# Larger expert slot capacity, and a reworked two-block down projection in the routed-expert loop

A Trainium2 kernel in raw Bass, reviewed for correctness before it was run.

## The reference

~~~python
import functools
import jax
import jax.numpy as jnp
from jax import lax
import numpy as np
D_MODEL = 1024
BATCH = 1
SEQ = 1024
DEPTH = 1
DEC_BATCH = 8
DEC_SEQ = 8
PAST_LEN = 8192
PAGE_SIZE = 128
N_Q_HEADS = 8
N_KV_HEADS = 2
HEAD_DIM = 64
GQA_GROUP = N_Q_HEADS // N_KV_HEADS
ATT_WIDTH = N_Q_HEADS * HEAD_DIM
KV_WIDTH = N_KV_HEADS * HEAD_DIM
WINDOW = 128
ROPE_THETA = 500000.0
ROT_DIM = HEAD_DIM // 4
POOL_WINDOWS = (2, 4, 8, 16)
POOL_GROUPS = 4
POOL_WIDTH = D_MODEL - ATT_WIDTH
POOL_GROUP_DIM = POOL_WIDTH // POOL_GROUPS
POOL_STATE = 15
MIX_WIDTH = ATT_WIDTH + POOL_WIDTH
IN_WIDTH = ATT_WIDTH + 2 * KV_WIDTH + POOL_WIDTH
N_EXPERTS = 64
TOP_K = 8
N_EXPERT_GROUPS = 8
TOPK_GROUPS = 4
D_EXPERT = 256
D_SHARED = 256
ROUTED_SCALE = 2.5
EXPERT_BLOCK = 128
PLE_DIM = 256
EPS = 1e-6
kernel_name = 'hymba_swa_sink_pool_moe_ple_step'
def rmsnorm(x, g):
    xf = x.astype(jnp.float32)
    y = xf * lax.rsqrt(jnp.mean(xf * xf, axis=-1, keepdims=True) + EPS)
    return (y * g.astype(jnp.float32)).astype(x.dtype)
def swiglu(x, w_gate, w_up, w_down):
    return (jax.nn.silu(x @ w_gate) * (x @ w_up)) @ w_down
def partial_rope(x, pos):
    half = ROT_DIM // 2
    inv = ROPE_THETA ** (-jnp.arange(half, dtype=jnp.float32) * 2.0 / ROT_DIM)
    ang = pos.astype(jnp.float32)[:, None] * inv[None, :]
    cos = jnp.cos(ang)[:, None, :]
    sin = jnp.sin(ang)[:, None, :]
    xr = x[..., :ROT_DIM].astype(jnp.float32)
    x1, x2 = xr[..., :half], xr[..., half:]
    rot = jnp.concatenate([x1 * cos - x2 * sin, x2 * cos + x1 * sin], axis=-1)
    return jnp.concatenate([rot.astype(x.dtype), x[..., ROT_DIM:]], axis=-1)
def sink_attention(q, k, v, mask, sinks):
    s = jnp.einsum('...qhgd,...khd->...hgqk', q.astype(jnp.float32), k.astype(jnp.float32)) * (HEAD_DIM ** -0.5)
    s = jnp.where(mask[..., None, None, :, :], s, -jnp.inf)
    sink = sinks.astype(jnp.float32).reshape(N_KV_HEADS, GQA_GROUP)[:, :, None, None]
    m = jnp.maximum(jnp.max(s, axis=-1, keepdims=True), sink)
    e = jnp.exp(s - m)
    p = e / (jnp.sum(e, axis=-1, keepdims=True) + jnp.exp(sink - m))
    o = jnp.einsum('...hgqk,...khd->...qhgd', p, v.astype(jnp.float32))
    return o.astype(q.dtype)
def attend_prompt(q, k, v, sinks):
    B, S = q.shape[:2]
    nb = S // WINDOW
    qb = q.reshape(B, nb, WINDOW, N_KV_HEADS, GQA_GROUP, HEAD_DIM)
    kb = k.reshape(B, nb, WINDOW, N_KV_HEADS, HEAD_DIM)
    vb = v.reshape(B, nb, WINDOW, N_KV_HEADS, HEAD_DIM)
    kk = jnp.concatenate([jnp.concatenate([jnp.zeros_like(kb[:, :1]), kb[:, :-1]], axis=1), kb], axis=2)
    vv = jnp.concatenate([jnp.concatenate([jnp.zeros_like(vb[:, :1]), vb[:, :-1]], axis=1), vb], axis=2)
    qpos = jnp.arange(S, dtype=jnp.int32).reshape(nb, WINDOW)
    kpos = qpos[:, :1] - WINDOW + jnp.arange(2 * WINDOW, dtype=jnp.int32)[None, :]
    diff = qpos[:, :, None] - kpos[:, None, :]
    mask = (diff >= 0) & (diff <= WINDOW) & (kpos[:, None, :] >= 0)
    o = sink_attention(qb, kk, vv, mask, sinks)
    return o.reshape(B, S, ATT_WIDTH), k[:, -WINDOW:], v[:, -WINDOW:]
def attend_sample(q, k, v, sinks, k_cache, v_cache, q_pos):
    B, S = q.shape[:2]
    C = k_cache.shape[1]
    kk = jnp.concatenate([k_cache.astype(k.dtype), k], axis=1)
    vv = jnp.concatenate([v_cache.astype(v.dtype), v], axis=1)
    kpos = jnp.concatenate([q_pos[0] - C + jnp.arange(C, dtype=jnp.int32), q_pos])
    diff = q_pos[:, None] - kpos[None, :]
    mask = (diff >= 0) & (diff <= WINDOW) & (kpos[None, :] >= 0)
    o = sink_attention(q, kk, vv, mask, sinks)
    return o.reshape(B, S, ATT_WIDTH), kk[:, -C:], vv[:, -C:]
def pool_mix(u_ext, q_pos, w_pool, pool_scale):
    B, n = u_ext.shape[0], q_pos.shape[0]
    f = u_ext.astype(jnp.float32)
    cs = jnp.concatenate([jnp.zeros_like(f[:, :1]), jnp.cumsum(f, axis=1)], axis=1)
    hi = cs[:, POOL_STATE + 1:]
    parts = []
    for g, w in enumerate(POOL_WINDOWS):
        c0, c1 = g * POOL_GROUP_DIM, (g + 1) * POOL_GROUP_DIM
        lo = cs[:, POOL_STATE + 1 - w:POOL_STATE + 1 - w + n, c0:c1]
        count = jnp.minimum(q_pos + 1, w).astype(jnp.float32)[:, None]
        parts.append((hi[..., c0:c1] - lo) / count)
    d = (jnp.concatenate(parts, axis=-1) - f[:, POOL_STATE:]).reshape(B, n, POOL_GROUPS, POOL_GROUP_DIM)
    y = jnp.einsum('bsgc,gcd->bsgd', d, w_pool.astype(jnp.float32)).reshape(B, n, POOL_WIDTH)
    return (y * pool_scale.astype(jnp.float32)).astype(u_ext.dtype)
def routed_experts(xf, idx, wts, w_gate, w_up, w_down):
    T, D = xf.shape
    A = T * TOP_K
    n_blocks = -(-A // EXPERT_BLOCK) + N_EXPERTS
    flat_e = idx.reshape(A).astype(jnp.int32)
    flat_tok = jnp.repeat(jnp.arange(T, dtype=jnp.int32), TOP_K)
    flat_w = wts.reshape(A)
    order = jnp.argsort(flat_e)
    e_sorted = flat_e[order]
    counts = jnp.bincount(flat_e, length=N_EXPERTS).astype(jnp.int32)
    padded = (counts + EXPERT_BLOCK - 1) // EXPERT_BLOCK * EXPERT_BLOCK
    pad_end = jnp.cumsum(padded)
    pad_start = pad_end - padded
    start = jnp.cumsum(counts) - counts
    dest = pad_start[e_sorted] + jnp.arange(A, dtype=jnp.int32) - start[e_sorted]
    slots = n_blocks * EXPERT_BLOCK
    slot_tok = jnp.full((slots,), T, jnp.int32).at[dest].set(flat_tok[order])
    slot_w = jnp.zeros((slots,), xf.dtype).at[dest].set(flat_w[order])
    block_start = jnp.arange(n_blocks, dtype=jnp.int32) * EXPERT_BLOCK
    block_e = jnp.minimum(jnp.searchsorted(pad_end, block_start, side='right'), N_EXPERTS - 1)
    x_pad = jnp.concatenate([xf, jnp.zeros((1, D), xf.dtype)], axis=0)
    def body(acc, blk):
        tok, w, e = blk
        xb = x_pad[tok]
        yb = swiglu(xb, w_gate[e], w_up[e], w_down[e]) * w[:, None]
        return acc.at[tok].add(yb), None
    acc, _ = lax.scan(body, jnp.zeros((T + 1, D), xf.dtype),
                      (slot_tok.reshape(n_blocks, EXPERT_BLOCK), slot_w.reshape(n_blocks, EXPERT_BLOCK), block_e))
    return acc[:T]
def moe_ffn(x, w_router, router_bias, w_exp_gate, w_exp_up, w_exp_down, w_sh_gate, w_sh_up, w_sh_down):
    B, S, D = x.shape
    xf = x.reshape(B * S, D)
    T = xf.shape[0]
    scores = jax.nn.sigmoid(xf.astype(jnp.float32) @ w_router.astype(jnp.float32))
    biased = scores + router_bias.astype(jnp.float32)
    grp_score = jnp.sum(lax.top_k(biased.reshape(T, N_EXPERT_GROUPS, -1), 2)[0], axis=-1)
    _, top_g = lax.top_k(grp_score, TOPK_GROUPS)
    gmask = jnp.any(top_g[..., None] == jnp.arange(N_EXPERT_GROUPS)[None, None, :], axis=1)
    emask = jnp.repeat(gmask, N_EXPERTS // N_EXPERT_GROUPS, axis=1)
    _, idx = lax.top_k(jnp.where(emask, biased, -jnp.inf), TOP_K)
    sel = jnp.take_along_axis(scores, idx, axis=1)
    wts = (sel / jnp.sum(sel, axis=-1, keepdims=True) * ROUTED_SCALE).astype(xf.dtype)
    routed = routed_experts(xf, idx, wts, w_exp_gate, w_exp_up, w_exp_down)
    shared = swiglu(xf, w_sh_gate, w_sh_up, w_sh_down)
    return (routed + shared).reshape(B, S, D)
def decoder_layer(h, p_i, q_pos, attend, pool_prefix, g_mix, w_in, w_pool, pool_scale, g_att_out, g_pool_out,
                  w_out, g_ffn, w_router, router_bias, w_exp_gate, w_exp_up, w_exp_down, w_sh_gate, w_sh_up,
                  w_sh_down, g_ple, w_ple_gate, w_ple_proj):
    B, S, _ = h.shape
    z = rmsnorm(h, g_mix) @ w_in
    q = z[..., :ATT_WIDTH].reshape(B, S, N_Q_HEADS, HEAD_DIM)
    k = z[..., ATT_WIDTH:ATT_WIDTH + KV_WIDTH].reshape(B, S, N_KV_HEADS, HEAD_DIM)
    v = z[..., ATT_WIDTH + KV_WIDTH:ATT_WIDTH + 2 * KV_WIDTH].reshape(B, S, N_KV_HEADS, HEAD_DIM)
    u = z[..., ATT_WIDTH + 2 * KV_WIDTH:]
    q = partial_rope(q, q_pos).reshape(B, S, N_KV_HEADS, GQA_GROUP, HEAD_DIM)
    k = partial_rope(k, q_pos)
    o_att, k_state, v_state = attend(q, k, v)
    u_ext = jnp.concatenate([pool_prefix.astype(u.dtype), u], axis=1)
    o_pool = pool_mix(u_ext, q_pos, w_pool, pool_scale)
    mixed = jnp.concatenate([rmsnorm(o_att, g_att_out), rmsnorm(o_pool, g_pool_out)], axis=-1)
    h = h + mixed @ w_out
    h = h + moe_ffn(rmsnorm(h, g_ffn), w_router, router_bias, w_exp_gate, w_exp_up, w_exp_down,
                    w_sh_gate, w_sh_up, w_sh_down)
    h = h + (p_i.astype(h.dtype) @ w_ple_proj) * jax.nn.sigmoid(rmsnorm(h, g_ple) @ w_ple_gate)
    return h, k_state, v_state, u_ext[:, -POOL_STATE:]
def setup_inputs(seed: int = 0) -> dict:
    key = jax.random.key(seed)
    ks = jax.random.split(key, 32)
    def nrm(k, shape, scale):
        return jax.random.normal(k, shape, jnp.float32) * scale
    win = min(WINDOW, PAST_LEN)
    L = DEPTH
    return {
        'x_prompt': nrm(ks[0], (BATCH, SEQ, D_MODEL), 1.0),
        'x_sample': nrm(ks[1], (DEC_BATCH, DEC_SEQ, D_MODEL), 1.0),
        'cache_k': nrm(ks[2], (L, DEC_BATCH, win, N_KV_HEADS, HEAD_DIM), 1.0),
        'cache_v': nrm(ks[3], (L, DEC_BATCH, win, N_KV_HEADS, HEAD_DIM), 1.0),
        'state_pool': nrm(ks[4], (L, DEC_BATCH, POOL_STATE, POOL_WIDTH), 1.0),
        'p_prompt': nrm(ks[5], (L, BATCH, SEQ, PLE_DIM), 1.0),
        'p_sample': nrm(ks[6], (L, DEC_BATCH, DEC_SEQ, PLE_DIM), 1.0),
        'g_mix': 1.0 + nrm(ks[7], (L, D_MODEL), 0.02),
        'w_in': nrm(ks[8], (L, D_MODEL, IN_WIDTH), D_MODEL ** -0.5),
        'attn_sinks': nrm(ks[9], (L, N_Q_HEADS), 1.0),
        'w_pool': nrm(ks[10], (L, POOL_GROUPS, POOL_GROUP_DIM, POOL_GROUP_DIM), POOL_GROUP_DIM ** -0.5),
        'pool_scale': 1.0 + nrm(ks[11], (L, POOL_WIDTH), 0.1),
        'g_att_out': 1.0 + nrm(ks[12], (L, ATT_WIDTH), 0.02),
        'g_pool_out': 1.0 + nrm(ks[13], (L, POOL_WIDTH), 0.02),
        'w_out': nrm(ks[14], (L, MIX_WIDTH, D_MODEL), MIX_WIDTH ** -0.5),
        'g_ffn': 1.0 + nrm(ks[15], (L, D_MODEL), 0.02),
        'w_router': nrm(ks[16], (L, D_MODEL, N_EXPERTS), D_MODEL ** -0.5),
        'router_bias': nrm(ks[17], (L, N_EXPERTS), 0.01),
        'w_exp_gate': nrm(ks[18], (L, N_EXPERTS, D_MODEL, D_EXPERT), D_MODEL ** -0.5),
        'w_exp_up': nrm(ks[19], (L, N_EXPERTS, D_MODEL, D_EXPERT), D_MODEL ** -0.5),
        'w_exp_down': nrm(ks[20], (L, N_EXPERTS, D_EXPERT, D_MODEL), D_EXPERT ** -0.5),
        'w_sh_gate': nrm(ks[21], (L, D_MODEL, D_SHARED), D_MODEL ** -0.5),
        'w_sh_up': nrm(ks[22], (L, D_MODEL, D_SHARED), D_MODEL ** -0.5),
        'w_sh_down': nrm(ks[23], (L, D_SHARED, D_MODEL), D_SHARED ** -0.5),
        'g_ple': 1.0 + nrm(ks[24], (L, D_MODEL), 0.02),
        'w_ple_gate': nrm(ks[25], (L, D_MODEL, D_MODEL), D_MODEL ** -0.5),
        'w_ple_proj': nrm(ks[26], (L, PLE_DIM, D_MODEL), PLE_DIM ** -0.5),
        'g_final': 1.0 + nrm(ks[27], (D_MODEL,), 0.02),
    }
def reference(x_prompt, x_sample, cache_k, cache_v, state_pool, p_prompt, p_sample, g_mix, w_in, attn_sinks,
              w_pool, pool_scale, g_att_out, g_pool_out, w_out, g_ffn, w_router, router_bias, w_exp_gate,
              w_exp_up, w_exp_down, w_sh_gate, w_sh_up, w_sh_down, g_ple, w_ple_gate, w_ple_proj, g_final):
    hp, hs = x_prompt, x_sample
    kp, vp, pp, ksl, vsl, psl = [], [], [], [], [], []
    pos_p = jnp.arange(x_prompt.shape[1], dtype=jnp.int32)
    pos_s = PAST_LEN + jnp.arange(x_sample.shape[1], dtype=jnp.int32)
    for i in range(DEPTH):
        lw = (g_mix[i], w_in[i], w_pool[i], pool_scale[i], g_att_out[i], g_pool_out[i], w_out[i], g_ffn[i],
              w_router[i], router_bias[i], w_exp_gate[i], w_exp_up[i], w_exp_down[i], w_sh_gate[i], w_sh_up[i],
              w_sh_down[i], g_ple[i], w_ple_gate[i], w_ple_proj[i])
        att_p = functools.partial(attend_prompt, sinks=attn_sinks[i])
        prefix_p = jnp.zeros((hp.shape[0], POOL_STATE, POOL_WIDTH), hp.dtype)
        hp, k1, v1, s1 = decoder_layer(hp, p_prompt[i], pos_p, att_p, prefix_p, *lw)
        att_s = functools.partial(attend_sample, sinks=attn_sinks[i], k_cache=cache_k[i], v_cache=cache_v[i],
                                  q_pos=pos_s)
        hs, k2, v2, s2 = decoder_layer(hs, p_sample[i], pos_s, att_s, state_pool[i], *lw)
        kp.append(k1)
        vp.append(v1)
        pp.append(s1)
        ksl.append(k2)
        vsl.append(v2)
        psl.append(s2)
    y_prompt = rmsnorm(hp, g_final)
    y_sample = rmsnorm(hs, g_final)
    return (y_prompt, y_sample, jnp.stack(kp), jnp.stack(vp), jnp.stack(pp), jnp.stack(ksl), jnp.stack(vsl), jnp.stack(psl))
_drawn_inputs = setup_inputs
def setup_inputs(seed=0):
    import zlib
    import numpy as np
    out = dict(_drawn_inputs(seed))
    spreads = {}
    factors = {'g_ple': 154.406, 'g_final': 30.096}
    for name, (base, spread) in spreads.items():
        noise = np.random.default_rng([zlib.crc32(name.encode()), seed]).standard_normal(out[name].shape)
        drawn = base * np.exp(spread * noise) if base else spread * noise
        out[name] = jnp.asarray(drawn.astype(out[name].dtype))
    for name, factor in factors.items():
        out[name] = (out[name] * factor).astype(out[name].dtype)
    return out
~~~

## The kernel before

This version passed the check below.

Parts that the change does not touch are left out, as marked.

~~~python
from contextlib import ExitStack
import numpy as np
import concourse.bass as bass
from concourse import mybir
F32 = mybir.dt.float32
F32R = mybir.dt.float32r
BF16 = mybir.dt.bfloat16
I32 = mybir.dt.int32
U32 = mybir.dt.uint32
ALU = mybir.AluOpType
ACT = mybir.ActivationFunctionType
AX = mybir.AxisListType
P = 128
D = 1024
SEQ = 1024
PROMPT_TILES = SEQ // P
SEQS = 8
STEPS = 8
NS = SEQS * STEPS
TILES = PROMPT_TILES + 1
SAMPLE = PROMPT_TILES
LAST_PROMPT = PROMPT_TILES - 1
PAST = 8192
HEADS, KV_HEADS, HD = 8, 2, 64
GROUP = HEADS // KV_HEADS
ATT = HEADS * HD
KV = KV_HEADS * HD
POOL = D - ATT
IN_W = ATT + 2 * KV + POOL
K0, V0, U0 = ATT, ATT + KV, ATT + 2 * KV
WINDOW = 128
HALF = HD // 8
THETA = 500000.0
POOL_WINDOWS = (2, 4, 8, 16)
PG = len(POOL_WINDOWS)
PREFIX = 15
KC = D // P
E = 64
EG = 8
TOP = 8
TOP_GROUPS = 4
FE = 256
FC = FE // P
ROUTED_SCALE = 2.5
PLE = 256
EPS = 1e-6
SCALE = HD ** -0.5
NEG = -1e30
CAP = 140
ROUNDS = -(-(SEQ + NS) // CAP)
BLK = (P, CAP - P)
OVER_ROW = E * CAP
SPARE_ROW = OVER_ROW + (SEQ + NS) * TOP
Y_ROWS = SPARE_ROW + CAP
def after(eng, sem, value):
    if not (isinstance(value, int) and value <= 0):
        eng.wait_ge(sem, value)
def pool_after(pool, passed, sem, value):
    after(pool, sem, value)
    pool.sem_inc(passed, 1)
class Chain:
    def __init__(self, eng, sem):
        self.eng, self.sem, self.n = eng, sem, 0
    def did(self, ins):
        ins.then_inc(self.sem, 1)
        self.n += 1
    def wait(self):
        self.eng.wait_ge(self.sem, self.n)
    def clear(self):
        self.wait()
        self.eng.sem_clear(self.sem)
        self.n = 0
def rstd(own, pool, dst, src, width, half, ready):
    own.did(pool.tensor_scalar(dst, src, 1.0 / width, EPS, ALU.mult, ALU.add))
    own.wait()
    pool.tensor_tensor(dst, dst, half, ALU.pow).then_inc(ready, 1)
def build(nc, a, o, c):
    rows_dram = nc.dram_tensor("rows_dram", (TILES * P, D), F32, kind="Internal").ap()
    y_dram = nc.dram_tensor("y_dram", (Y_ROWS, D), F32, kind="Internal").ap()
    o_dram = nc.dram_tensor("o_dram", (4, P, HD), F32, kind="Internal").ap()
    with ExitStack() as ctx:
        def sb(name, shape, dt=F32):
            return ctx.enter_context(nc.sbuf_tensor(name, shape, dt))
        keep = dict(
            resid=sb("resid", [P, TILES, D]),
            ident=sb("ident", [P, P]),
            w_big=sb("w_big", [P, KC * IN_W]),
            raw_g=sb("raw_g", [P, KC, FE]), raw_u=sb("raw_u", [P, KC, FE]), raw_d=sb("raw_d", [P, FC, D]),
            place=sb("place", [P, E + 3, TILES]),
            **{n: ctx.enter_context(nc.semaphore(n)) for n in ("g_ld", "u_ld", "d_ld", "router_ld", "output_ld", "passed")},
        )
        mixer(nc, a, o, c, keep, o_dram)
        keep |= dict(
            w8=sb("w8", [P, TILES, TOP]),
            slots=sb("slots", [P, TILES * TOP], I32),
            rounds=sb("rounds", [1, 1], I32),
            y_row=sb("y_row", [1, ROUNDS * E], I32),
            fill=sb("fill", [1, ROUNDS * E], I32),
        )
        with ExitStack() as split:
            for m in "gud":
                for part in ("hi", "lo"):
                    name = f"{part}_{m}"
                    keep[name] = split.enter_context(nc.sbuf_tensor(name, keep[f"raw_{m}"].shape, F32R))
                    keep[f"{part}_set_{m}"] = ctx.enter_context(nc.semaphore(f"{part}_set_{m}"))
            router(nc, a, c, keep, rows_dram, y_dram)
            experts(nc, a, c, keep, rows_dram, y_dram)
        output(nc, a, o, keep, y_dram)
def router_weights(a, c, keep):
    parts = (("s_gate", KC * FE, a["w_sh_gate"][0].rearrange("(p k) f -> p k f", k=KC), dict(k=KC)),
             ("s_up", KC * FE, a["w_sh_up"][0].rearrange("(p k) f -> p k f", k=KC), dict(k=KC)),
             ("s_down", FC * D, a["w_sh_down"][0].rearrange("(f p) d -> p f d", p=P), dict(k=FC)),
             ("g_ffn", D, a["g_ffn"][0:1, :].broadcast_to([P, D]), None),
             ("w_r", KC * E, a["w_router"][0].rearrange("(p k) e -> p k e", k=KC), dict(k=KC)),
             ("bias", E, a["router_bias"][0:1, :].broadcast_to([P, E]), None),
             ("iota_e", E, c["iota_e"], None), ("tri_f", P, c["tri"], None), ("valid", TILES, c["valid"], None))
    at, views = 0, {}
    for name, n, src, split in parts:
        place = keep["w_big"][:, at:at + n]
        views[name] = (place.rearrange("p (k f) -> p k f", **split) if split else place, src)
        at += n
    return views
HI_PARTS = dict(g=1, u=2, d=1)
def split_hi(act, keep, name, m, part):
    raw, hi = keep[f"raw_{name}"], keep[f"hi_{name}"]
    n = raw.shape[1] // HI_PARTS[name]
    w = slice(part * n, (part + 1) * n)
    act.activation(hi[:, w, :], raw[:, w, :], ACT.Copy).then_inc(keep[f"hi_set_{name}"], 1)
def split_lo(dve, keep, name, m):
    raw, hi, lo = keep[f"raw_{name}"], keep[f"hi_{name}"], keep[f"lo_{name}"]
    dve.wait_ge(keep[f"hi_set_{name}"], HI_PARTS[name] * (m + 1))
    dve.tensor_tensor(lo[:], raw[:], hi[:].bitcast(F32), ALU.subtract).then_inc(keep[f"lo_set_{name}"], 1)
def mixer(nc, a, o, c, keep, o_dram):
    resid, ident = keep["resid"], keep["ident"]
    with ExitStack() as ctx:
        def sb(name, shape, dt=F32):
            return ctx.enter_context(nc.sbuf_tensor(name, shape, dt))
        def sem(name):
            return ctx.enter_context(nc.semaphore(name))
        w_in = keep["w_big"][:].rearrange("p (k n) -> p k n", k=KC)
        w_out = sb("w_out", [P, KC, D])
        w_pool = sb("w_pool", [P, PG, P])
        g_mix = sb("g_mix", [P, D])
        g_mid = sb("g_mid", [P, D])
        p_scale = sb("p_scale", [P, POOL])
        sink = sb("sink", [P, HEADS])
        sink_s = sb("sink_s", [P, KV_HEADS])
        pick = sb("pick", [P, KV_HEADS, HEADS])
        picked = sb("picked", [P, KV_HEADS, HEADS])
        rope = sb("rope", [P, TILES, 2, HALF])
        amask = sb("amask", [P, 2, 2 * P])
        smask = sb("smask", [P, 2, P + NS])
        pmat = sb("pmat", [P, 3, PG, P])
        row = sb("row", [P, D])
        colT = sb("colT", [P, KC, P])
        colM = sb("colM", [P, KC, P])
        z = sb("z", [P, IN_W])
        rt = sb("rt", [P, 4, HEADS + KV_HEADS, HALF])
        qT = sb("qT", [P, GROUP, P])
        kT = sb("kT", [P, 2 * P])
        v_prev = sb("v_prev", [P, KV])
        u_prev = sb("u_prev", [P, POOL])
        prob = sb("prob", [P, HEADS, 2 * P])
        probT = sb("probT", [P, HEADS, 2, P])
        dT = sb("dT", [P, PG, P])
        mix = sb("mix", [P, D])
        junk = sb("junk", [P, D], BF16)
        st = sb("st", [P, 8])
        half = sb("half", [P, 2])
        mx = sb("mx", [P, HEADS])
        m8 = sb("m8", [P, 3, HEADS])
        den = sb("den", [P, HEADS])
        rden = sb("rden", [P, HEADS])
        late = keep["raw_d"][:].rearrange("p f d -> p (f d)")
        vc = late[:, 0:SEQS * KV].rearrange("p (b k) -> p b k", b=SEQS)
        ustate = late[0:SEQS * PREFIX, 1024:1024 + POOL]
        pmat_s = late[:, 1536:2048].rearrange("p (a g q) -> p a g q", a=2, g=PG)
        o_s = keep["place"][:].rearrange("p e t -> p (e t)")[:, 0:4 * HD].rearrange("p (c d) -> p c d", c=4)
        kc = probT[:].rearrange("p h b q -> p (h b q)")[:, 0:SEQS * KV].rearrange("p (b k) -> p b k", b=SEQS)
        kcT = probT[:].rearrange("p h b q -> p (h b q)")[:, SEQS * KV:2 * SEQS * KV].rearrange(
            "p (b k) -> p b k", b=SEQS)
        prob_s = prob[:].rearrange("p h k -> p (h k)")[:, 0:4 * (P + NS)].rearrange("p (c k) -> p c k", c=4)
        ptc = prob[:].rearrange("p h k -> p (h k)")[:, 1024:1024 + 4 * P].rearrange("p (c k) -> p c k", c=4)
        ptn = prob[:].rearrange("p h k -> p (h k)")[:, 1536:1536 + 4 * P].rearrange("p (c k) -> p c k", c=4)
        X = [ctx.enter_context(nc.psum_tensor(f"X{i}", [P, 512], F32)) for i in range(2)]
        Z = [ctx.enter_context(nc.psum_tensor(f"Z{i}", [P, 512], F32)) for i in range(2)]
        S = [ctx.enter_context(nc.psum_tensor(f"S{i}", [P, 512], F32)) for i in range(4)]
        x0_ld, g_mix_ld, x_ld, wout_ld, c_ld, late_ld, cache_ld = (sem(n) for n in (
            "x0_ld", "g_mix_ld", "x_ld", "wout_ld", "c_ld", "late_ld", "cache_ld"))
        win_ld = [sem(f"win_ld{i}") for i in range(3)]
        ident_set, zeroed, sumsq, xs_ready, x_tr, x_ev, z_done, zq_ev, zk_ev = (sem(n) for n in (
            "ident_set", "zeroed", "sumsq", "xs_ready", "x_tr", "x_ev", "z_done", "zq_ev", "zk_ev"))
        roped, d_done, dT_ev, qk_tr, qk_ev, s_done, y_done, m_ready, p_ready = (sem(n) for n in (
            "roped", "d_done", "dT_ev", "qk_tr", "qk_ev", "s_done", "y_done", "m_ready", "p_ready"))
        pt_tr, pt_dve, pt_act, o_done, prev_copied, mix_raw, mix_sq, mixed, m_tr, m_ev = (
            sem(n) for n in ("pt_tr", "pt_dve", "pt_act", "o_done", "prev_copied", "mix_raw", "mix_sq", "mixed",
                             "m_tr", "m_ev"))
        proj_done, added = ([sem(f"{n}{half}") for half in range(2)] for n in ("proj_done", "added"))
        kv_out, kc_tr, kc_ev, pts_ev, os_ready, o_st, o_back, copied = (sem(n) for n in (
            "kv_out", "kc_tr", "kc_ev", "pts_ev", "os_ready", "o_st", "o_back", "copied"))
        dve_own, pool_own, x_rstd, m_rstd = sem("dve_own_mixer"), sem("pool_own_mixer"), sem("x_rstd"), sem("m_rstd")
        NCONST = 8
        Z_IN = ((S[1], 0, 512), (S[2], 512, 1024), (S[3], 1024, IN_W))
# ... lines 204 to 304 left out
        def _(pe):
# ... lines 306 to 343 left out
            def pool_map(t, n):
                pe.wait_ge(dT_ev, t + 1)
                for g in range(PG):
                    ins = pe.matmul(X[0][0:n, g * P:(g + 1) * P], dT[:, g, 0:n] if n == P else
                                    dT[:].rearrange("p g q -> p (g q)")[:, g * n:(g + 1) * n],
                                    w_pool[:, g, :], start=True, stop=True)
                ins.then_inc(y_done, 1)
            def project_out(t, n, half):
                pe.wait_ge(m_ev, 2 * t + 2)
# ... lines 353 to 454 left out
        def _(act):
# ... lines 456 to 476 left out
            def mix_squares(t, n):
                act.wait_ge(mix_raw, 2 * t + (2 if n == P else 1))
                act.wait_ge(sumsq, t + 2 if n == P else TILES)
                after(act, mixed, t)
                act.activation(junk[0:n, 0:ATT], mix[0:n, 0:ATT], ACT.Square, accum_out=st[0:n, 2:3]).then_inc(mix_sq, 1)
# ... lines 482 to 537 left out
        def _(dve):
# ... lines 539 to 584 left out
            def pool_scale(t, n):
                dve.wait_ge(y_done, t + 1)
                dve.tensor_tensor(mix[0:n, ATT:D], X[0][0:n, :], p_scale[0:n, :], ALU.mult).then_inc(mix_raw, 1)
            def mix_norm(t, n):
# ... lines 589 to 686 left out
def router(nc, a, c, keep, rows_dram, y_dram):
    resid, ident, place, w8, slots, rounds, y_row = (
        keep[n] for n in ("resid", "ident", "place", "w8", "slots", "rounds", "y_row"))
    LAST = TILES - 1
    with ExitStack() as ctx:
        def sb(name, shape, dt=F32):
            return ctx.enter_context(nc.sbuf_tensor(name, shape, dt))
        def sem(name):
            return ctx.enter_context(nc.semaphore(name))
# ... lines 696 to 734 left out
        X = [ctx.enter_context(nc.psum_tensor(f"RX{i}", [P, 512], F32)) for i in range(2)]
        R, G, U, C = (ctx.enter_context(nc.psum_tensor(n, [P, 512], F32)) for n in ("RR", "RG", "RU", "RC"))
        Y = [ctx.enter_context(nc.psum_tensor(f"RY{i}", [P, 512], F32)) for i in range(2)]
        sumsq, row_ready, row_st, x_tr, x_ev, r_done, g_done, u_done, e_ready, s_ready, h_ready, y_done = (
            sem(n) for n in ("sumsq2", "row_ready", "row_st", "x_tr2", "x_ev2", "r_done", "g_done", "u_done",
                             "e_ready", "s_ready", "h_ready2", "y_done2"))
# ... lines 741 to 782 left out
        def _(pe):
# ... lines 784 to 791 left out
            def tile(t, following):
# ... lines 793 to 811 left out
                for half in range(2):
                    for f in range(FC):
                        ins = pe.matmul(Y[half][:], hid[:, f, :], s_down[:, f, half * 512:(half + 1) * 512],
                                        start=(f == 0), stop=(f == FC - 1))
                    ins.then_inc(y_done, 1)
            transposes(0)
            pe.wait_ge(keep["router_ld"], 16 * 9)
# ... lines 819 to 861 left out
        def _(dve):
# ... lines 863 to 949 left out
            def tile(t, then):
# ... lines 951 to 954 left out
                for half in range(2):
                    dve.wait_ge(y_done, 2 * t + half + 1)
                    w = slice(half * 512, (half + 1) * 512)
                    dve.tensor_tensor(resid[:, t, w], Y[half][:], resid[:, t, w], ALU.add).then_inc(y_added, 1)
# ... lines 959 to 1019 left out
            own.wait()
            own.did(dve.tensor_scalar(row_of, row_of, -1.0, None, ALU.add))
            own.clear()
            dve.wait_ge(rounds_known, 1)
            n_rounds = dve.value_load(rounds[0:1, 0:1], min_val=1, max_val=ROUNDS)
            with dve.If(n_rounds > 1):
                for t in range(TILES):
                    own.did(dve.tensor_tensor(
                        hot[:], iota_e.rearrange("p (a e) -> p a e", a=1).broadcast_to([P, TOP, E]),
                        idx8[:, t, :].rearrange("p (k e) -> p k e", e=1).broadcast_to([P, TOP, E]), ALU.is_equal))
                    own.wait()
                    hot_sum(shift[:], sel8[:])
                    own.did(dve.tensor_scalar(v8[:], pos8[:, t, :], CAP + 0.5, None, ALU.is_gt))
                    own.wait()
                    own.did(dve.tensor_tensor(sel8[:], sel8[:], v8[:], ALU.mult))
                    own.wait()
                    own.did(dve.tensor_tensor(row_of[:, t * TOP:(t + 1) * TOP], row_of[:, t * TOP:(t + 1) * TOP],
                                              sel8[:], ALU.add))
                own.clear()
            own.did(dve.tensor_tensor(
                tmp[:, 1, :].rearrange("p (t k) -> p t k", k=TOP), row_of.rearrange("p (t k) -> p t k", k=TOP),
                valid.rearrange("p (t k) -> p t k", k=1).broadcast_to([P, TILES, TOP]), ALU.mult))
            own.wait()
            own.did(dve.tensor_copy(slots[:], tmp[:, 1, :]))
            own.wait()
def experts(nc, a, c, keep, rows_dram, y_dram):
    ident, place, rounds, y_row = (keep[n] for n in ("ident", "place", "rounds", "y_row"))
    raw = dict(g=keep["raw_g"], u=keep["raw_u"], d=keep["raw_d"])
    ld = dict(g=keep["g_ld"], u=keep["u_ld"], d=keep["d_ld"])
    with ExitStack() as ctx:
        def sb(name, shape, dt=F32):
            return ctx.enter_context(nc.sbuf_tensor(name, shape, dt))
        def sem(name):
            return ctx.enter_context(nc.semaphore(name))
        hi = {m: keep[f"hi_{m}"] for m in "gud"}
        lo = {m: keep[f"lo_{m}"] for m in "gud"}
        x_hi = sb("x_hi", [P, KC, CAP], F32R)
        x_lo = sb("x_lo", [P, KC, CAP], F32R)
        h_hi = sb("h_hi", [P, FC, CAP], F32R)
        h_lo = sb("h_lo", [P, FC, CAP], F32R)
        rows = sb("rows", [P, 2, D])
        y = sb("y", [P, 2, D])
        sig = sb("sig", [P, FC, CAP])
        h1 = sb("h1", [P, FC, CAP])
        h2 = sb("h2", [P, FC, CAP])
        hot = sb("hot_slots", [P, TILES, 2 * P], BF16)
        iota1_f = sb("iota1_f", [P, CAP])
        iota1 = sb("iota1", [P, CAP], BF16)
        tok_f = sb("tok_f", [P, TILES, 2])
        tok = sb("tok", [P, TILES, 2], BF16)
        idx = sb("idx", [P, 2], I32)
        idx_f = sb("idx_f", [P, 2])
        warm = sb("warm", [1, 2])
        GU = [ctx.enter_context(nc.psum_tensor(f"GU{i}", [P, 512], F32)) for i in range(2)]
        T = [ctx.enter_context(nc.psum_tensor(f"T{i}", [P, 512], F32)) for i in range(4)]
        Y = [ctx.enter_context(nc.psum_tensor(f"Y{i}", [P, 512], F32)) for i in range(2)]
        L = T[3][:, 2 * CAP:2 * CAP + 4]
        lo_set = {m: keep[f"lo_set_{m}"] for m in "gud"}
        consts, hot_ready, l_done, idx_ready, rows_ld, x_tr, x_hi_ev, x_lo_ev = (
            sem(n) for n in ("consts3", "hot_ready", "l_done", "idx_ready", "rows_ld", "x_tr3", "x_hi_ev", "x_lo_ev"))
        g_used, gu_done, sig_ready, h_ready, y_done, y_ev, y_st = (
            sem(n) for n in ("g_used", "gu_done", "sig_ready", "h_ready3", "y_done3", "y_ev", "y_st"))
        act_passed, warmed = sem("act_passed"), sem("warmed")
        dve_own, pool_on = sem("dve_own_experts"), sem("pool_on")
        NJ = E + 1
        NL = E + 2
        NH = E + 3
        block = ctx.enter_context(nc.Block())
        def each_round(eng, body):
            n = eng.value_load(rounds[0:1, 0:1], min_val=1, max_val=ROUNDS)
            with eng.Fori(0, n) as r:
                body(r)
        @block.sync
        def _(sp):
            def load(e, m):
                for name, w in (("g", "w_exp_gate"), ("u", "w_exp_up"), ("d", "w_exp_down")):
                    src = a[w][0][bass.ds(e, 1)]
                    src = (src.rearrange("e (f p) d -> p (e f) d", p=P) if name == "d" else
                           src.rearrange("e (p k) f -> p (e k) f", k=KC))
                    sp.wait_ge(lo_set[name], m + 1)
                    sp.dma_start(raw[name][:], src).then_inc(ld[name], 16)
            sp.dma_start(iota1_f[:], c["iota1"]).then_inc(y_st, 16)
            sp.dma_start(tok_f[:], c["tok"]).then_inc(consts, 16)
            def one_round(r):
                with sp.Fori(0, E - 1) as n:
                    e = sp.snap(n + 1)
                    load(e, r * E + n)
                load(0, r * E + (E - 1))
            each_round(sp, one_round)
            sp.dma_start(output_weights(keep)[0],
                         a["w_ple_gate"][0].rearrange("(p k) n -> p k n", k=KC)).then_inc(keep["output_ld"], 16)
            sp.dma_start(output_weights(keep)[1],
                         a["w_ple_proj"][0].rearrange("(f p) d -> p f d", p=P)).then_inc(keep["output_ld"], 16)
        @block.gpsimd
        def _(pool):
            pool.memset(hot[:, :, CAP:2 * P], 0.0).then_inc(pool_on, 1)
            pool.memset(warm[:], 0.0).then_inc(pool_on, 1)
            def one_round(r):
                with pool.Fori(0, NL) as k:
                    pool_after(pool, keep["passed"], idx_ready, r * NL + k + 2)
                    pool_after(pool, keep["passed"], x_tr, 4 * (r * NJ + k) + 1)
                    for b in range(2):
                        pool.indirect_dma_start(
                            out=rows[0:BLK[b], b, :], out_offset=None, in_=rows_dram[:, :],
                            in_offset=bass.IndirectOffsetOnAxis(ap=idx[0:BLK[b], b:b + 1], axis=0),
                        ).then_inc(rows_ld, 16)
                pool_after(pool, keep["passed"], rows_ld, 32 * NL * r + 32 * NL)
            each_round(pool, one_round)
        @block.tensor
        def _(pe):
            def three(out, lhs, rhs, first, last):
                for i, (x, w) in enumerate(((0, 0), (0, 1), (1, 0))):
                    ins = pe.matmul(out, lhs[x], rhs[w], start=first and i == 0, stop=last and i == 2)
                return ins
            def make_list(j, h, rows_read):
                pe.wait_ge(hot_ready, h + 1)
                pe.wait_ge(idx_ready, j + 1)
                pe.wait_ge(x_lo_ev, rows_read)
                for b in range(2):
                    for t in range(TILES):
                        ins = pe.matmul(L[:, 2 * b:2 * b + 2], hot[:, t, b * P:(b + 1) * P], tok[:, t, :],
                                        start=(t == 0), stop=(t == TILES - 1))
                ins.then_inc(l_done, 1)
            def transposes(j, gathered):
                pe.wait_ge(rows_ld, 32 * gathered)
                for i in range(4):
                    bank = T[i]
                    if i == 0:
                        pe.wait_ge(x_lo_ev, 4 * j + 1)
                    for k in range(2):
                        for b in range(2):
                            ins = pe.transpose(bank[:, k * CAP + b * P:k * CAP + b * P + BLK[b]],
                                               rows[0:BLK[b], b, (2 * i + k) * P:(2 * i + k + 1) * P],
                                               ident[0:BLK[b], 0:BLK[b]])
                    ins.then_inc(x_tr, 1)
            def gate_up(m):
                for mat, off in (("g", 0), ("u", CAP)):
                    pe.wait_ge(lo_set[mat], m + 1)
                    for f in range(FC):
                        for k in range(KC):
                            w = slice(f * P, (f + 1) * P)
                            ins = three(GU[f][:, off:off + CAP], (hi[mat][:, k, w], lo[mat][:, k, w]),
                                        (x_hi[:, k, :], x_lo[:, k, :]), k == 0, k == KC - 1)
                        if mat == "u":
                            ins.then_inc(gu_done, 1)
                    if mat == "g":
                        ins.then_inc(g_used, 1)
            def down(m):
                filled = pe.value_load(keep["fill"][0:1, bass.ds(m, 1)], min_val=0, max_val=SEQ + NS)
                pe.wait_ge(lo_set["d"], m + 1)
                down_block(m, 0)
                with pe.If(filled > P):
                    down_block(m, 1)
                with pe.If(filled < P + 1):
                    pe.wait_ge(y_done, 4 * m + 2)
                    pe.sem_inc(y_done, 2)
            def down_block(m, b):
                for half in range(2):
                    q = 2 * b + half
                    rows_b = slice(b * P, b * P + BLK[b])
                    cols = slice(half * 512, (half + 1) * 512)
                    pe.wait_ge(y_ev, 4 * m + q + 1)
                    for f in range(FC):
                        if q == 0:
                            pe.wait_ge(h_ready, 2 * m + f + 1)
                        ins = three(Y[half][0:BLK[b], :], (h_hi[:, f, rows_b], h_lo[:, f, rows_b]),
                                    (hi["d"][:, f, cols], lo["d"][:, f, cols]), f == 0, f == FC - 1)
                    ins.then_inc(y_done, 1)
            pe.wait_ge(consts, 16)
            pe.wait_ge(pool_on, 1)
            def one_round(r):
                make_list(r * NL, r * NH, 4 * r * NJ + 1)
                transposes(r * NJ, r * NL + 1)
                make_list(r * NL + 1, r * NH + 1, 4 * r * NJ + 5)
                with pe.Fori(0, E) as n:
                    pe.wait_ge(x_lo_ev, 4 * (r * NJ + n) + 5)
                    gate_up(r * E + n)
                    make_list(r * NL + n + 2, r * NH + n + 2, 4 * (r * NJ + n) + 5)
                    transposes(r * NJ + n + 1, r * NL + n + 2)
                    down(r * E + n)
            each_round(pe, one_round)
        @block.scalar
        def _(act):
            def x_parts(j):
                for i in range(4):
                    act.wait_ge(x_tr, 4 * j + i + 2)
                    act.activation(x_hi[:, 2 * i:2 * i + 2, :], T[i][:, 0:2 * CAP].rearrange(
                        "p (k q) -> p k q", k=2), ACT.Copy).then_inc(x_hi_ev, 1)
            act.sem_inc(x_tr, 1)
            act.sem_inc(y_ev, 1)
            act.wait_ge(pool_on, 2)
            act.wait_ge(ld["d"], 16)
            split_hi(act, keep, "d", 0, 0)
            def copy_out(m, q):
                b, half = divmod(q, 2)
                act.wait_ge(y_done, 4 * m + q + 1)
                act.activation(y[0:BLK[b], b, half * 512:(half + 1) * 512], Y[half][0:BLK[b], :],
                               ACT.Copy).then_inc(y_ev, 1)
            def store(first, m, b):
                at = act.snap(first + b * P)
                act.wait_ge(y_ev, 4 * m + 2 * b + 4)
                act.dma_start(y_dram[bass.ds(at, BLK[b])], y[0:BLK[b], b, :]).then_inc(y_st, 16)
            def one_round(r):
                x_parts(r * NJ)
                with act.Fori(0, E) as n:
                    m = r * E + n
                    j = r * NJ + n + 1
                    first = act.value_load(y_row[0:1, bass.ds(m, 1)], min_val=0, max_val=SPARE_ROW)
                    act.activation(warm[:], warm[:], ACT.Sigmoid).then_inc(warmed, 1)
                    act.wait_ge(ld["g"], 16 * m + 32)
                    act.wait_ge(g_used, m + 1)
                    split_hi(act, keep, "g", m + 1, 0)
                    for f in range(FC):
                        act.wait_ge(gu_done, 2 * m + f + 1)
                        act.activation(sig[:, f, :], GU[f][:, 0:CAP], ACT.Sigmoid).then_inc(sig_ready, 1)
                    x_parts(j)
                    act.wait_ge(ld["u"], 16 * m + 32)
                    split_hi(act, keep, "u", m + 1, 0)
                    act.wait_ge(y_st, 32 * m + 16)
                    copy_out(m, 0)
                    split_hi(act, keep, "u", m + 1, 1)
                    copy_out(m, 1)
                    store(first, m, 0)
                    copy_out(m, 2)
                    copy_out(m, 3)
                    store(first, m, 1)
                    act.wait_ge(ld["d"], 16 * m + 32)
                    split_hi(act, keep, "d", m + 1, 0)
                act.wait_ge(y_st, 32 * E * r + 32 * E + 16)
                act.sem_inc(act_passed, 1)
            each_round(act, one_round)
        @block.vector
        def _(dve):
            own = Chain(dve, dve_own)
            def one_hot(j, e):
                dve.wait_ge(l_done, j + 1)
                dve.tensor_tensor(hot[:, :, 0:CAP],
                                  iota1[:].rearrange("p (a s) -> p a s", a=1).broadcast_to([P, TILES, CAP]),
                                  place[:, e, :].rearrange("p (t a) -> p t a", a=1).broadcast_to([P, TILES, CAP])
                                  if isinstance(e, int) else
                                  place[:, bass.ds(e, 1), :].rearrange("p a t -> p t a").broadcast_to(
                                      [P, TILES, CAP]),
                                  ALU.is_equal).then_inc(hot_ready, 1)
            def to_index(j):
                dve.wait_ge(l_done, j + 2)
                own.did(dve.tensor_reduce(idx_f[:], L.rearrange("p (b a) -> p b a", a=2), AX.X, ALU.add))
                own.wait()
                dve.tensor_copy(idx[:], idx_f[:]).then_inc(idx_ready, 1)
            def x_parts(j):
                for i in range(4):
                    w = slice(2 * i, 2 * i + 2)
                    dve.wait_ge(x_hi_ev, 4 * j + i + 1)
                    dve.tensor_tensor(x_lo[:, w, :], T[i][:, 0:2 * CAP].rearrange("p (k q) -> p k q", k=2),
                                      x_hi[:, w, :].bitcast(F32), ALU.subtract).then_inc(x_lo_ev, 1)
            def hidden(m, f):
                dve.wait_ge(sig_ready, 2 * m + f + 1)
                own.did(dve.tensor_tensor(h1[:, f, :], sig[:, f, :], GU[f][:, 0:CAP], ALU.mult))
                own.wait()
                own.did(dve.tensor_tensor(h2[:, f, :], h1[:, f, :], GU[f][:, CAP:2 * CAP], ALU.mult))
                own.wait()
                own.did(dve.tensor_copy(h_hi[:, f, :], h2[:, f, :]))
                own.wait()
                dve.tensor_tensor(h_lo[:, f, :], h2[:, f, :], h_hi[:, f, :].bitcast(F32),
                                  ALU.subtract).then_inc(h_ready, 1)
            dve.sem_inc(l_done, 1)
            dve.sem_inc(idx_ready, 1)
            dve.sem_inc(x_lo_ev, 1)
            dve.sem_inc(y_ev, 1)
            dve.wait_ge(consts, 16)
            dve.wait_ge(y_st, 16)
            own.did(dve.tensor_copy(iota1[:], iota1_f[:]))
            own.did(dve.tensor_copy(tok[:], tok_f[:]))
            own.clear()
            split_lo(dve, keep, "d", 0)
            def one_round(r):
                one_hot(r * NL, 0)
                to_index(r * NL)
                one_hot(r * NL + 1, 1)
                x_parts(r * NJ)
                to_index(r * NL + 1)
                one_hot(r * NL + 2, 2)
                own.clear()
                with dve.Fori(0, E) as n:
                    m = r * E + n
                    following = dve.snap(n + 3)
                    split_lo(dve, keep, "g", m + 1)
                    hidden(m, 0)
                    hidden(m, 1)
                    x_parts(r * NJ + n + 1)
                    split_lo(dve, keep, "u", m + 1)
                    to_index(r * NL + n + 2)
                    one_hot(r * NL + n + 3, following)
                    split_lo(dve, keep, "d", m + 1)
                    own.clear()
                dve.wait_ge(hot_ready, NH * r + NH)
                dve.wait_ge(rows_ld, 32 * NL * r + 32 * NL)
                own.did(dve.tensor_scalar(place[:], place[:], -float(CAP), None, ALU.add))
                own.clear()
            each_round(dve, one_round)
def output_weights(keep):
    return (keep["w_big"][:, 0:KC * D].rearrange("p (k n) -> p k n", k=KC),
            keep["w_big"][:, KC * D:KC * D + PLE // P * D].rearrange("p (f n) -> p f n", f=PLE // P))
def output(nc, a, o, keep, y_dram):
    resid, ident, w8, slots = (keep[n] for n in ("resid", "ident", "w8", "slots"))
    LAST = TILES - 1
    with ExitStack() as ctx:
        def sb(name, shape, dt=F32):
            return ctx.enter_context(nc.sbuf_tensor(name, shape, dt))
        def sem(name):
            return ctx.enter_context(nc.semaphore(name))
        w_gate, w_proj = output_weights(keep)
        ple = sb("ple", [P, TILES, PLE])
        g_ple = sb("g_ple", [P, D])
        g_fin = sb("g_fin", [P, D])
        yk = sb("yk", [P, TOP, D])
        idx = sb("idx_k", [P, TOP], I32)
        wk = sb("wk", [P, TOP])
        ple_t = sb("ple_t", [P, PLE])
# ... lines 1338 to 1346 left out
        X = [ctx.enter_context(nc.psum_tensor(f"OX{i}", [P, 512], F32)) for i in range(2)]
        XP = ctx.enter_context(nc.psum_tensor("OXP", [P, 512], F32))
        J = [ctx.enter_context(nc.psum_tensor(f"OJ{i}", [P, 512], F32)) for i in range(2)]
        G = [ctx.enter_context(nc.psum_tensor(f"OG{i}", [P, 512], F32)) for i in range(2)]
# ... lines 1351 to 1375 left out
        def _(pool):
# ... lines 1377 to 1391 left out
            def ple_inputs(t):
                if isinstance(t, int) and t == 0:
                    pool.wait_ge(w_ld, 16 * 4)
                else:
                    pool_after(pool, keep["passed"], p_tr, t)
                pool.tensor_copy(ple_t[:], ple[:, t, :]).then_inc(p_ready, 1)
# ... lines 1398 to 1595 left out
OUTS = {
# ... lines 1597 to 1602 left out
def kernel(**inputs):
# ... lines 1604 to 1607 left out
    def declare(prefix, named):
        aps = {}
        for name, x in named.items():
            x = np.ascontiguousarray(x)
            arrays[f"{prefix}_{name}"] = x
            aps[name] = nc.dram_tensor(f"{prefix}_{name}", x.shape, mybir.dt.from_np(x.dtype),
# ... lines 1614 to 1617 left out
    o = {name: nc.dram_tensor(f"out_{name}", shape, F32, kind="ExternalOutput").ap() for name, shape in OUTS.items()}
# ... lines 1619 to 1622 left out
~~~

## The change

The routed experts work on fixed-size slot lists. Raising the list from 140 to 212 slots should let the whole token load of every expert fit in one round, so the weights are streamed and split only once. The down projection now runs entirely inside a branch on the expert's fill. An expert with more than 128 tokens does both row blocks. A lighter one does the first block only, and its last matmul also credits the two counts of the skipped block, which removes the tensor engine's wait on itself.

~~~diff
--- before.py
+++ after.py
@@ -45,9 +45,9 @@
 PLE = 256
 EPS = 1e-6
 SCALE = HD ** -0.5
 NEG = -1e30
-CAP = 140
+CAP = 212
 ROUNDS = -(-(SEQ + NS) // CAP)
 BLK = (P, CAP - P)
 OVER_ROW = E * CAP
 SPARE_ROW = OVER_ROW + (SEQ + NS) * TOP
@@ -1166,15 +1166,14 @@
                         ins.then_inc(g_used, 1)
             def down(m):
                 filled = pe.value_load(keep["fill"][0:1, bass.ds(m, 1)], min_val=0, max_val=SEQ + NS)
                 pe.wait_ge(lo_set["d"], m + 1)
-                down_block(m, 0)
                 with pe.If(filled > P):
-                    down_block(m, 1)
+                    down_block(m, 0, 1)
+                    down_block(m, 1, 1)
                 with pe.If(filled < P + 1):
-                    pe.wait_ge(y_done, 4 * m + 2)
-                    pe.sem_inc(y_done, 2)
-            def down_block(m, b):
+                    down_block(m, 0, 3)
+            def down_block(m, b, counts):
                 for half in range(2):
                     q = 2 * b + half
                     rows_b = slice(b * P, b * P + BLK[b])
                     cols = slice(half * 512, (half + 1) * 512)
@@ -1183,9 +1182,9 @@
                         if q == 0:
                             pe.wait_ge(h_ready, 2 * m + f + 1)
                         ins = three(Y[half][0:BLK[b], :], (h_hi[:, f, rows_b], h_lo[:, f, rows_b]),
                                     (hi["d"][:, f, cols], lo["d"][:, f, cols]), f == 0, f == FC - 1)
-                    ins.then_inc(y_done, 1)
+                    ins.then_inc(y_done, counts if half else 1)
             pe.wait_ge(consts, 16)
             pe.wait_ge(pool_on, 1)
             def one_round(r):
                 make_list(r * NL, r * NH, 4 * r * NJ + 1)
~~~

## The check

The check is the build for the chip, then a run in the instruction-level simulator with its race detector on. The run must end, and the outputs must be finite and agree with the reference within bounds. The ways it can end:

A. it passes
B. a data race: two accesses to the same memory (SBUF, PSUM or DRAM) that nothing orders, a PSUM bank conflict among them
C. a semaphore race: a wait that different increments can meet, or an increment or clear that is not ordered with a wait and can change what the wait sees
D. deadlock or hang: instructions wait on each other for ever, whether the build finds the cycle, the simulator stops, or the run times out
E. NaN or inf turns up in an output or on the way
F. wrong values: finite, but they differ from the reference by more than the check allows
G. a read of memory that was never written or still holds another tile's data, or an access out of bounds
H. the build refuses the kernel: no space, an operand or instruction that the hardware rules do not allow, or a check of the builder such as low-precision accumulation
I. the chip stops the program with an error

## The review, before the run

**Counts on `y_done`.** ACT waits for `4 * m + q + 1` with q = 0..3, so each expert must add exactly four.
- Full branch: `down_block(m, 0, 1)` and `down_block(m, 1, 1)` add 1+1+1+1.
- Light branch: `down_block(m, 0, 3)` adds 1, then 3.
- `filled > P` and `filled < P + 1` are exclusive and exhaustive, so the base for m+1 is always 4m+4.
- In the light branch the jump from 4m+1 to 4m+4 comes from the completion of the last matmul into `Y[1]`. ACT therefore reads `Y[0]` and `Y[1]` for q = 1, 2, 3 only after both are written.

**`Y` reuse.** `y_ev` starts at 2 (one increment each from ACT and DVE).
- Waits 4m+1 and 4m+2 require copies 2 and 3 of expert m-1.
- Waits 4m+3 and 4m+4 require copies 0 and 1 of this expert.
- Each names the last reader of the bank about to be written, in either branch. The removed wait of PE on its own `y_done` protected no other buffer.

**Light-expert garbage.** Copies 2 and 3 read rows 0..83 of block 0's finite result and store them at `first + 128`. In round 0 that falls inside the expert's own 212 rows, in slots no token uses. Stores of successive experts are ordered by `act.wait_ge(y_st, 32 * m + 16)`.

**`h_hi`, `h_lo`, `hi_d`, `lo_d`.** Their rewrites follow ACT's `copy_out(m, 3)`, which needs 4m+4, that is, the last down matmul in both branches. The `h_ready` waits execute once per expert, since only one branch runs.

**PSUM.** 2+4+2 tensors fill the eight banks. `GU` uses 2*212 = 424 of 512 columns. `T` uses 424, and `L` sits at 424..427. The four transposes per bank cover 0–127, 128–211, 212–339 and 340–423, so `x_parts` reads no unwritten column. The order of `L` against the transposes is unchanged.

**SBUF.** Persistent tensors and the split weights take about 158,128 bytes per partition. The expert tensors take about 44,444, giving 202,572. The mixer phase already allocates about 209,980 and built, so this fits. `y_row` and `fill` shrink because `ROUNDS` falls from 8 to 6.

**Shapes.** `BLK` becomes (128, 84): 84 partitions for the second gather, transpose, down matmul and store, where 12 worked before. `hot` columns 212..255 are zeroed and 0..211 are written by `one_hot`, so `L` is complete. The HWDGE store of 84 rows uses fewer engines but still reaches the full increment of 16.

**Numerics.** `iota1` in BF16 holds integers up to 212, exact below 256. Row numbers up to 22,484 are exact in FP32. The three-product split is unchanged. `Y_ROWS` still leaves `CAP` rows after `SPARE_ROW`.

**One-round path.** The mean load is 1088*8/64 = 136, so one round is likely. The skipped `with dve.If(n_rounds > 1)` leaves the `own` chain at zero, because `own.clear()` stands before it and at its end. Weight prefetch past the last expert was already unconditional.

**Least trust.** `ins.then_inc(y_done, counts if half else 1)` puts an increment of 3 on a matmul. The Trainium skill's overview says compute semaphores increment by 1. The previous code used 2 only on a standalone `sem_inc`. If the builder restricts engine instructions to 1, it refuses here. The standalone add of 2 suggests a general add is encodable, and this last matmul directly follows another matmul, not a wait.

A second doubt is that both branches evaluate the same expressions `4 * m + q + 1` and `2 * m + f + 1`. A value cached in an untaken branch would be stale in the other. Ordinary scoping of the branch blocks should prevent that. Unshown router code and constants must follow `CAP` by name, as all visible code does.

Chances: A 79%, B 3%, C 3%, D 3%, E 1%, F 3%, G 2%, H 5%, I 1%.

Forecast: A

## The result

The version passed the check.

## Which parts matter

Each of these was run through the same check:

- the change without its part at lines 49 to 49 (from `CAP = 140`) of the kernel before: passed the check
- the change without its part at lines 1187 to 1187 (from `ins.then_inc(y_done, 1)`) of the kernel before: deadlocked ("DeadlockException: Deadlock detected! / simulate(): machine quiescent with 8 timeline(s) still parked — deadlock: /   core 0 I-2406: parked on SemWait { wait: SyncWait { sync_type: semaphore, id: 165, ant_name: Some("lo_set_d"), wait_mode: sem_ge_reg, wait_value: None, wait_reg: Some("SP_tmp_2393") }, receive_overhead_ns: 0 }")

## Why

**Four counts per expert on `y_done`.** ACT waits for `4 * m + q + 1` with q = 0, 1, 2, 3, so PE must add exactly four per expert. For `filled > P`, the two `down_block` calls add 1+1+1+1. For `filled < P + 1`, `down_block(m, 0, 3)` adds 1 and then 3, through `ins.then_inc(y_done, counts if half else 1)`. The conditions are exact complements, so one branch runs.

The run with this part left out shows how much rests on it. With the old `ins.then_inc(y_done, 1)` the light branch adds only 2, and the simulator deadlocked. Traced from the code, for the first light expert m:
- In ACT's code, `copy_out(m, 2)` comes before `split_hi(act, keep, "d", m + 1, 0)`. ACT parks in `copy_out(m, 2)`, which needs 4m+3, while `y_done` stands at 4m+2.
- In DVE's code, `split_lo(dve, keep, "d", m + 1)` first waits for `hi_set_d`, which that later ACT instruction raises. DVE parks.
- In PE's code the next `y_done` increment is in `down(m + 1)`, behind `pe.wait_ge(lo_set["d"], m + 1)`, which for expert m+1 needs m+2. PE parks there, waiting for DVE.

So ACT waits for PE, PE for DVE, and DVE for ACT. SP also waits for `lo_set["d"]` before its next load, which matches the printed line (`lo_set_d`, `SP_tmp_2393`). The other parked timelines are not named. The deadlock is consistent with at least one expert taking the light branch.

If `fill` holds token counts, the heavy branch ran too: 1088 * 8 = 8704 assignments exceed 64 * 128 = 8192, so some expert has more than 128. The lines that fill `fill` are left out.

**No false completion.** The old code waited for `y_done` before `pe.sem_inc(y_done, 2)`, because a bare increment could run ahead of the matmul. Now the 3 rides on the last matmul into `Y[1]`. The Trainium skill's PSUM page asks for this: attach the increment to the producing instruction. A bare `sem_inc` without the wait could let ACT copy out an unfinished bank (not run).

**Bank reuse.** `y_ev` starts at 2, one from ACT and one from DVE. After copies 0 to 2 of expert m it is 4m+5, exactly PE's first wait for expert m+1, `4 * m + q + 1` with q = 0. So `Y[0]` is overwritten only after its last copy. In the light branch copies 2 and 3 read block 0's product again, which is written and finite.

**Capacity.** `GU` and `T` hold 2 * 212 = 424 of 512 columns, and `L` takes 424 to 427. The limit is near: 2 * CAP + 4 must stay within 512, so CAP may not exceed 254. At 256, `L` would lie outside its bank (not run). `iota1` in BF16 stays exact up to 256, and `hot` has 256 columns, with 212 to 255 zeroed through `hot[:, :, CAP:2 * P]`. The expert tensors grow by 110 bytes per slot, 7,920 bytes per partition.

**What the evidence leaves open.** The run with `CAP = 140` and the new `down` also passed, so the rework does not depend on the larger capacity. The larger capacity with the old `down` was not run. No run shows how many rounds were taken, nor any timing. That the padding rows stored for a light expert go unused rests partly on router and output lines left out.

## On a chip

The simulator accepted an increment of 3 on a matmul, while the Trainium skill's overview states that compute semaphores increment by 1; whether the chip honours the 3 was not run. The skill's PSUM page says colliding accesses to one bank and quadrant raise an error on the chip; here the `y_done` and `y_ev` waits in the code keep PE and ACT apart on `Y`, and nothing shown comes from a chip.

## The review in hindsight

The review was right, and its count of `y_done` decided it: 1+1+1+1 in one branch, 1 and then 3 in the other, against ACT's four waits. The run with the increment line left as it was confirms that this count carries the change, since two missing counts ended in a deadlock. Its reading of `y_ev`, which starts at 2, also names the right last reader for each `Y` bank in both branches.

It named the increment of 3 as the place to trust least, on the grounds that the builder might refuse it. The check shows that the build and the simulator accept it.

One doubt was left open rather than closed: "Ordinary scoping of the branch blocks should prevent that" cites no line for the wait values computed in both branches. The pass is consistent with it but does not explain it. The review also gave the BF16 bound of 256 for `iota1` without stating how far the capacity could still grow; `L`, which ends at column 2 * CAP + 4, gives a tighter bound.

## What to carry to other kernels

When a branch skips work that another engine counts, add up the increments of every branch against that engine's waits. Here two missing counts on the light branch deadlocked the run. When crediting skipped work, check that the credit cannot arrive before the last instruction that produces data has completed, since a sequencer-only increment can fire while the matmul is still in flight. The kernel before waited on the matmul's own count first; this version attaches the credit to the matmul, which also calls for a check that the chip allows an increment above 1 there.
